# A change to a kernel

A Trainium2 kernel in Tile. Each change is traced through the code before it is run; then its result is given, and at the end why.

## The inputs

From the reference program:

~~~python
D_MODEL = 1024
BATCH = 1
SEQ = 4096
DEPTH = 1
DEC_BATCH = 1
DEC_SEQ = 32
PAST_LEN = 1024
CHUNK = 64
D_CONV = 512
CONV_A_WIDTH = 3
N_HEADS_GDN = 4
HEAD_DIM = 128
D_GDN = N_HEADS_GDN * HEAD_DIM
D_QKV = 3 * D_GDN
CONV_QKV_WIDTH = 4
D_MIX = D_CONV + D_GDN
PROJ_SIZES = (D_CONV, D_CONV, D_CONV, D_CONV, D_QKV, D_GDN, N_HEADS_GDN, N_HEADS_GDN)
D_PROJ = 4 * D_CONV + D_QKV + D_GDN + 2 * N_HEADS_GDN
RMS_EPS = 1e-6
L2_EPS = 1e-6
kernel_name = "hybrid_shortconv_gated_deltanet_stream_step"
_drawn_inputs = setup_inputs
def setup_inputs(seed: int = 0) -> dict:
    key = jax.random.key(seed)
    ks = jax.random.split(key, 16)
    f32 = jnp.float32
    x_prompt = jax.random.normal(ks[0], (BATCH, SEQ, D_MODEL), f32)
    x_sample = jax.random.normal(ks[1], (DEC_BATCH, DEC_SEQ, D_MODEL), f32)
    cache_conv_a = jax.random.normal(ks[2], (DEPTH, DEC_BATCH, CONV_A_WIDTH - 1, D_CONV), f32)
    cache_conv_qkv = jax.random.normal(ks[3], (DEPTH, DEC_BATCH, CONV_QKV_WIDTH - 1, D_QKV), f32)
    state_gdn = 0.1 * jax.random.normal(ks[4], (DEPTH, DEC_BATCH, N_HEADS_GDN, HEAD_DIM, HEAD_DIM), f32)
    ln_pre = 1.0 + 0.01 * jax.random.normal(ks[5], (DEPTH, D_MODEL), f32)
    w_in = jax.random.normal(ks[6], (DEPTH, D_MODEL, D_PROJ), f32) * D_MODEL ** -0.5
    conv_a_w = jax.random.normal(ks[7], (DEPTH, CONV_A_WIDTH, D_CONV), f32) * CONV_A_WIDTH ** -0.5
    conv_qkv_w = jax.random.normal(ks[8], (DEPTH, CONV_QKV_WIDTH, D_QKV), f32) * CONV_QKV_WIDTH ** -0.5
    a_log = jnp.log(jax.random.uniform(ks[9], (DEPTH, N_HEADS_GDN), f32, 1.0, 16.0))
    dt_bias = 0.1 * jax.random.normal(ks[10], (DEPTH, N_HEADS_GDN), f32)
    gdn_norm_w = 1.0 + 0.01 * jax.random.normal(ks[11], (DEPTH, HEAD_DIM), f32)
    w_out = jax.random.normal(ks[12], (DEPTH, D_MIX, D_MODEL), f32) * D_MIX ** -0.5
    ln_post = 1.0 + 0.01 * jax.random.normal(ks[13], (DEPTH, D_MODEL), f32)
    return {"x_prompt": x_prompt, "x_sample": x_sample,
            "cache_conv_a": cache_conv_a, "cache_conv_qkv": cache_conv_qkv, "state_gdn": state_gdn,
            "ln_pre": ln_pre, "w_in": w_in, "conv_a_w": conv_a_w, "conv_qkv_w": conv_qkv_w,
            "a_log": a_log, "dt_bias": dt_bias, "gdn_norm_w": gdn_norm_w,
            "w_out": w_out, "ln_post": ln_post}
def setup_inputs(seed=0):
    import zlib
    import numpy as np
    out = dict(_drawn_inputs(seed))
    spreads = {}
    factors = {'state_gdn': 25.52,
     'ln_pre': 3.383,
     'dt_bias': 4.901,
     'gdn_norm_w': 64.0,
     'ln_post': 42.063,
     'cache_conv_a': 4.179,
     'cache_conv_qkv': 3.889}
    for name, (base, spread) in spreads.items():
        noise = np.random.default_rng([zlib.crc32(name.encode()), seed]).standard_normal(out[name].shape)
        drawn = base * np.exp(spread * noise) if base else spread * noise
        out[name] = __import__('jax').numpy.asarray(drawn.astype(out[name].dtype))
    for name, factor in factors.items():
        out[name] = (out[name] * factor).astype(out[name].dtype)
    return out
~~~

## The kernel

This version passes the check below.

~~~python
import math
from contextlib import ExitStack
import concourse.bass as bass
import concourse.tile as tile
from concourse import mybir
from concourse._compat import with_exitstack
from concourse.masks import make_identity
F16 = mybir.dt.float16
BF16 = mybir.dt.bfloat16
F32 = mybir.dt.float32
I32 = mybir.dt.int32
AF = mybir.ActivationFunctionType
ALU = mybir.AluOpType
PSUM = bass.MemoryType.PSUM
DRAM = bass.MemoryType.DRAM
P = 128
D = 1024
KT = D // P
NH = 4
NB1 = 256
NB2 = 512
EPS = 1e-6
HS = 10
WS = 14
EXP_MASK = 0x7F800000
BIT = 1 << 23
def bc(ap, axis, n):
    shape = list(ap.shape)
    shape.insert(axis, n)
    return ap.unsqueeze(axis).to_broadcast(shape)
@with_exitstack
def hybrid_kernel(
    ctx: ExitStack,
    tc: tile.TileContext,
    x_prompt, x_sample, cache_conv_a, cache_conv_qkv, state_gdn, ln_pre, w_in,
    conv_a_w, conv_qkv_w, a_log, dt_bias, gdn_norm_w, w_out, ln_post,
    y_prompt, y_sample, nca_p, ncq_p, ngd_p, nca_s, ncq_s, ngd_s,
):
    nc = tc.nc
    V, G, A, T = nc.vector, nc.gpsimd, nc.scalar, nc.tensor
    SEQ = x_prompt.shape[1]
    NS = x_sample.shape[1]
    dma = nc.sync.dma_start
    x_p, x_s = x_prompt[0], x_sample[0]
    w_in, w_out = w_in[0], w_out[0]
    cp = ctx.enter_context(tc.tile_pool(name="cp", bufs=1))
    wp = ctx.enter_context(tc.tile_pool(name="wp", bufs=1))
    dp = ctx.enter_context(tc.tile_pool(name="dp", bufs=1, space=DRAM))
    def const(shape, dtype, name):
        return cp.tile(shape, dtype, tag=name, name=name)
    ident = const([P, P], F32, "ident")
    make_identity(nc, ident)
    tri = const([P, P], BF16, "tri")
    G.memset(tri, 1.0)
    G.affine_select(out=tri, in_=tri, pattern=[[1, P]], compare_op=ALU.is_ge, fill=0.0,
                    base=0, channel_multiplier=-1)
    rev = const([P, P], BF16, "rev")
    V.tensor_scalar(rev, tri, -1.0, 1.0, ALU.mult, ALU.add)
    hm = const([P, 1], F32, "hm")
    V.memset(hm[0:64], 1.0)
    V.memset(hm[64:128], 0.0)
    ctr = const([P, P + 1], BF16, "ctr")
    V.tensor_scalar(ctr[:, 0:P], tri, hm, None, ALU.subtract)
    V.tensor_scalar(ctr[:, P:P + 1], hm, -1.0, None, ALU.mult)
    ctr_s = const([NS, NS + 1], BF16, "ctrs")
    V.memset(ctr_s, 0.0)
    V.tensor_copy(ctr_s[:, 0:NS], tri[0:NS, 0:NS])
    ones16 = const([P, P], BF16, "ones16")
    V.memset(ones16, 1.0)
    one1 = const([1, 1], F32, "one1")
    V.memset(one1, 1.0)
    mneg = const([P, P], F32, "mneg")
    G.memset(mneg, 0.0)
    G.affine_select(out=mneg, in_=mneg, pattern=[[1, P]], compare_op=ALU.is_ge, fill=-1e4,
                    base=0, channel_multiplier=-1)
    lnp = const([P, KT], F32, "lnp")
    dma(lnp, ln_pre[0].rearrange("(k p) -> p k", p=P))
    nea = const([P, NH], F32, "nea")
    dma(nea, a_log[0:1, :].to_broadcast([P, NH]))
    A.activation(nea, nea, AF.Exp)
    V.tensor_scalar(nea, nea, -1.0, None, ALU.mult)
    dtb = const([P, NH], F32, "dtb")
    dma(dtb, dt_bias[0:1, :].to_broadcast([P, NH]))
    gwc = const([P, 1], F32, "gwc")
    dma(gwc, gdn_norm_w[0].rearrange("(p o) -> p o", o=1))
    usc = const([P, 32], F32, "usc")
    ug = const([P, 8], F32, "ug")
    cw = const([P, 4, 12], F32, "cw")
    ca = const([P, 3, 4], F32, "ca")
    def rsqrt(x, y, t):
        V.tensor_scalar(t.bitcast(I32), x.bitcast(I32), 1, None, ALU.logical_shift_right)
        V.tensor_scalar(y.bitcast(I32), t.bitcast(I32), -1, float(0x5F3759DF), ALU.mult, ALU.add)
        for _ in range(3):
            V.tensor_tensor(t, y, y, ALU.mult)
            V.scalar_tensor_tensor(t, t, -0.5, x, ALU.mult, ALU.mult)
            V.scalar_tensor_tensor(y, t, 1.5, y, ALU.add, ALU.mult)
    NB2P = SEQ // NB2
    hTd = [dp.tile([P, 2, KT, NB2], F16, tag=f"hTd{i}", name=f"hTd{i}") for i in range(NB2P)]
    hTd_s = dp.tile([P, 2, KT, NS], F16, tag="hTds", name="hTds")
    mgd = [dp.tile([P, NH, NB2], F32, tag=f"mgd{i}", name=f"mgd{i}") for i in range(NB2P)]
    mgd_s = dp.tile([P, NH, NS], F32, tag="mgds", name="mgds")
    wad = [dp.tile([P, 2, KT, P], F16, tag=f"wad{i}", name=f"wad{i}") for i in range(16)]
    blocks1 = [dict(s=1, n=NS, o=0, C=NS, first=True, last=True, id="s")]
    for i in range(SEQ // NB1):
        blocks1.append(dict(s=0, n=NB1, o=i * NB1, C=P, first=i == 0, last=i == SEQ // NB1 - 1, id=str(i)))
    blocks2 = [dict(s=1, n=NS, o=0, first=True, last=True, id="s")]
    for i in range(NB2P):
        blocks2.append(dict(s=0, n=NB2, o=i * NB2, first=i == 0, last=i == NB2P - 1, id=str(i)))
    def w_tile(slot, ct):
        hi = wp.tile([P, KT, P], F16, tag=f"wh{slot}", name=f"wh_{ct}")
        lo = wp.tile([P, KT, P], F16, tag=f"wl{slot}", name=f"wl_{ct}")
        return hi, lo
    W = {}
    wg = wp.tile([P, KT, 16], F16, tag="wg", name="wg")
    pp = ctx.enter_context(tc.tile_pool(name="pp", bufs=2, space=PSUM))
    def bank(tag, shape, nm):
        return pp.tile(shape, F32, tag=tag, bufs=1 if tag in "om" else 2, name=f"{tag}{nm}")
    early = ExitStack()
    late = ExitStack()
    pl = late.enter_context(tc.tile_pool(name="pl", bufs=1, side="right"))
    pe = early.enter_context(tc.tile_pool(name="pe", bufs=1, side="left"))
    def te(shape, dtype, tag, bufs=1, nm=""):
        return pe.tile(shape, dtype, tag=tag, bufs=bufs, name=f"{tag}{nm}")
    def tl(shape, dtype, tag, bufs=1, nm=""):
        return pl.tile(shape, dtype, tag=tag, bufs=bufs, name=f"{tag}{nm}")
    def prep(ct, hi, lo, c0, n, uout=None, urow_out=None):
        w = te([P, D], F32, "xt", 3, f"w{ct}").rearrange("p (k c) -> p k c", k=KT)[:, :, :n]
        dma(w, w_in[:, c0:c0 + n].rearrange("(k p) c -> p k c", p=P))
        V.tensor_tensor(w, w, bc(lnp, 2, n), ALU.mult)
        ab = te([P, D], BF16, "jb", 1, f"w{ct}").rearrange("p (k c) -> p k c", k=KT)[:, :, :n]
        A.activation(ab, w, AF.Abs)
        L = bank("g", [P, P], f"L{ct}")[:, :n]
        for k in range(KT):
            T.matmul(L, ones16, ab[:, k, :], start=k == 0, stop=k == KT - 1)
        e = te([P, P], I32, "we", 1, f"_{ct}")[:, :n]
        V.tensor_scalar(e.bitcast(F32), L, 2.0 ** -100, None, ALU.max)
        V.tensor_scalar(e, e, EXP_MASK, None, ALU.bitwise_and)
        s = te([P, P], I32, "wsc", 1, f"_{ct}")[:, :n]
        V.tensor_scalar(s, e, -1, float((254 + WS) * BIT), ALU.mult, ALU.add)
        V.tensor_tensor(w, w, bc(s.bitcast(F32), 1, KT), ALU.mult)
        A.activation(hi, w, AF.Copy)
        G.tensor_tensor(lo, w, hi, ALU.subtract)
        if urow_out is not None:
            V.tensor_scalar(urow_out.bitcast(I32), e, 1, float(-(WS + HS) * BIT), ALU.mult, ALU.add)
        else:
            u = te([1, P], I32, "wu", 1, f"_{ct}")
            V.tensor_scalar(u, e[0:1, :], 1, float(-(WS + HS) * BIT), ALU.mult, ALU.add)
            up = bank("g", [P, 1], f"u{ct}")
            T.matmul(up, u.bitcast(F32), one1, start=True, stop=True)
            V.tensor_copy(uout, up)
    order = {"exp": None, "silu": None}
    def queued(kind, fn):
        other = order["silu" if kind == "exp" else "exp"]
        if other is not None:
            with tc.issue_after(other):
                i = fn()
        else:
            i = fn()
        order[kind] = getattr(i, "ins", i)
    def xprep(b):
        n = b["n"]
        sfx = "s" if b["s"] else ""
        hi = te([P, KT, NS if b["s"] else NB1], F16, "hhi" + sfx, 1 if b["s"] else 2, b["id"])
        lo = te([P, KT, NS if b["s"] else NB1], F16, "hlo" + sfx, 1 if b["s"] else 2, b["id"])
        src = x_s if b["s"] else x_p
        for t0 in range(0, n, P):
            m = min(P, n - t0)
            nm = f"{b['id']}_{t0}"
            xt = te([P, D], F32, "xt", 3, nm)
            dma(xt[:m], src[b["o"] + t0:b["o"] + t0 + m, :])
            jb = te([P, D], BF16, "jb", 1, nm)
            ss = te([P, 3], F32, "xss", 2, nm)[:m]
            A.activation(jb[:m], xt[:m], AF.Square, accum_out=ss[:, 0:1])
            V.tensor_scalar(ss[:, 0:1], ss[:, 0:1], 2.0 ** (-2 * HS) / D, EPS * 2.0 ** (-2 * HS), ALU.mult, ALU.add)
            rsqrt(ss[:, 0:1], ss[:, 1:2], ss[:, 2:3])
            A.activation(xt[:m], xt[:m], AF.Copy, scale=ss[:, 1:2])
            for q in range(2):
                tp = bank("g", [P, 4, P], f"x{nm}_{q}")
                for k in range(4):
                    T.transpose(tp[:, k, :m], xt[:m, (4 * q + k) * P:(4 * q + k + 1) * P], ident[:m, :m])
                A.activation(hi[:, 4 * q:4 * q + 4, t0:t0 + m], tp[:, :, :m], AF.Copy)
                V.tensor_tensor(lo[:, 4 * q:4 * q + 4, t0:t0 + m], tp[:, :, :m],
                                hi[:, 4 * q:4 * q + 4, t0:t0 + m], ALU.subtract)
        if b["s"]:
            dma(hTd_s[:, 0], hi)
            dma(hTd_s[:, 1], lo)
        else:
            dst, o = hTd[b["o"] // NB2], b["o"] % NB2
            dma(dst[:, 0, :, o:o + n], hi)
            dma(dst[:, 1, :, o:o + n], lo)
        b["hi"], b["lo"] = hi, lo
    def gates(b):
        C = b["C"]
        nch = b["nch"] = b["n"] // C
        nr = nch * NH
        hi, lo = b["hi"], b["lo"]
        nm = b["id"]
        def small(shape, tag, dtype=F32, bufs=2):
            return (tl if tag in ("E3", "bl", "bls") else te)(shape, dtype, tag, bufs, nm)
        gp = bank("g", [P, 2, 16], f"gate{nm}")[:C, :nch]
        for c in range(nch):
            for k in range(KT):
                T.matmul(gp[:, c, :], hi[:, k, c * C:(c + 1) * C], wg[:, k, :], start=k == 0, stop=False)
            for k in range(KT):
                T.matmul(gp[:, c, 0:8], lo[:, k, c * C:(c + 1) * C], wg[:, k, 0:8], start=False, stop=k == KT - 1)
        g16 = small([P, 2, 16], "g16")[:C, :nch]
        V.tensor_copy(g16, gp)
        z = small([P, 2, 8], "gz")[:C, :nch]
        V.tensor_tensor(z, g16[:, :, 0:8], g16[:, :, 8:16], ALU.add)
        V.tensor_tensor(z, z, bc(ug[:C], 1, nch), ALU.mult)
        V.tensor_tensor(z[:, :, 0:4], z[:, :, 0:4], bc(dtb[:C], 1, nch), ALU.add)
        ex = small([P, 2, 8], "gex")[:C, :nch]
        V.scalar_tensor_tensor(ex[:, :, 0:4], z[:, :, 0:4], -1.0, z[:, :, 0:4], ALU.mult, ALU.min)
        V.tensor_scalar(ex[:, :, 4:8], z[:, :, 4:8], -1.0, None, ALU.mult)
        queued("exp", lambda: A.activation(ex, ex, AF.Exp))
        u = small([P, 2, 8], "gu")[:C, :nch]
        V.tensor_scalar(u, ex, 1.0, None, ALU.add)
        sp = small([P, 2, 4], "gsp")[:C, :nch]
        queued("exp", lambda: A.activation(sp, u[:, :, 0:4], AF.Ln))
        ru = small([P, 2, 8], "ru")[:C, :nch]
        V.reciprocal(ru, u)
        beta = small([P, 2, NH], "beta")[:C, :nch]
        V.tensor_copy(beta, ru[:, :, 4:8])
        V.scalar_tensor_tensor(u[:, :, 0:4], u[:, :, 0:4], 1.0, ex[:, :, 0:4], ALU.subtract, ALU.subtract)
        V.tensor_tensor(u[:, :, 0:4], u[:, :, 0:4], ru[:, :, 0:4], ALU.mult)
        V.tensor_tensor(sp, sp, u[:, :, 0:4], ALU.subtract)
        V.scalar_tensor_tensor(sp, z[:, :, 0:4], 0.0, sp, ALU.max, ALU.add)
        V.tensor_tensor(sp, sp, bc(nea[:C], 1, nch), ALU.mult)
        spf = sp.rearrange("p c h -> p (c h)")
        g3 = small([P, 3, 8], "g3", BF16)[:C, :, :nr]
        V.tensor_copy(g3[:, 0], spf)
        V.tensor_tensor(spf, spf, g3[:, 0], ALU.subtract)
        V.tensor_copy(g3[:, 1], spf)
        V.tensor_tensor(g3[:, 2], spf, g3[:, 1], ALU.subtract)
        cm = ctr if C == P else ctr_s
        cs = bank("g", [P, 512], f"cs{nm}")
        pc = cs[:C, 0:9 * nr].rearrange("p (t a e) -> p t a e", t=3, a=3)
        for t, m in enumerate((rev[:C, :C], tri[:C, :C], cm[:C, :C])):
            T.matmul(pc[:, t], m, g3, start=True, stop=True)
        prow = cs[:nr, 128:128 + C + 1]
        for a in range(3):
            T.matmul(prow, g3[:, a, :], cm[:C, :C + 1], start=a == 0, stop=a == 2)
        T.transpose(cs[:nr, 288:288 + C], beta.rearrange("p c h -> p (c h)"), ident[:C, :C])
        E3 = small([P, 4, 8], "E3", bufs=3)[:, :, :nr]
        V.tensor_reduce(E3[:C, 1:4], pc.rearrange("p t a e -> p t e a"), axis=mybir.AxisListType.X, op=ALU.add)
        row = small([8, P + 1], "row", bufs=1)[:nr, :C + 1]
        V.tensor_copy(row, prow)
        brow = small([8, P], "brow", bufs=1)[:nr, :C]
        V.tensor_copy(brow, cs[:nr, 288:288 + C])
        nb = C // 32
        gd = dp.tile([8, P + 1], F32, tag="gd", bufs=2, name=f"gd{nm}")[:nr, :C + 1]
        dma(gd, row)
        bd = dp.tile([8, P], F32, tag="bd", bufs=2, name=f"bd{nm}")[:nr, :C]
        dma(bd, brow)
        sfx = "s" if b["s"] else ""
        bl = small([P, 32], "bl" + sfx, bufs=1)
        if nr * nb < 32:
            V.memset(bl, 0.0)
        for g in range(4):
            dma(bl[32 * g:32 * g + nr * nb], bd.rearrange("r (b i) -> r b i", i=32))
        b["bl"] = bl
        b["gd"], b["E3"] = gd, E3
        E3v = E3.rearrange("p t (c h) -> p t c h", h=NH)
        b["egl"], b["ed"], b["e1"], b["beta"] = E3v[:, 0], E3v[:C, 1], E3v[:C, 2], beta
    def decays(b):
        C, nch, E3 = b["C"], b["nch"], b["E3"]
        nr = nch * NH
        sfx = "s" if b["s"] else ""
        gB = te([P, nr, C + 1], F32, "gB" + sfx, 1, b["id"])
        dma(gB, b["gd"].unsqueeze(0).to_broadcast([P, nr, C + 1]))
        V.tensor_tensor(E3[:, 0], gB[:, :, C - 1], gB[:, :, C], ALU.subtract)
        def exps():
            if C < P:
                A.activation(E3[:, 0], E3[:, 0], AF.Exp)
                return A.activation(E3[:C, 1:3], E3[:C, 1:3], AF.Exp)
            return A.activation(E3[:, 0:3], E3[:, 0:3], AF.Exp)
        queued("exp", exps)
        E = gB[:C, :, :C]
        for c in range(nch):
            for i in range(c * NH, (c + 1) * NH):
                V.scalar_tensor_tensor(E[:, i], E[:, i], E3[:C, 3, i:i + 1], mneg[:C, :C], ALU.subtract, ALU.min)
            queued("exp", lambda: A.activation(E[:, c * NH:(c + 1) * NH], E[:, c * NH:(c + 1) * NH], AF.Exp))
        b["E"] = E
    def proj(b, cts, nm):
        n = b["n"]
        pt = bank("pj", [P, 2, NB1], f"{b['id']}_{nm}")
        for i, ct in enumerate(cts):
            wh, wl = W[ct]
            for k in range(KT):
                T.matmul(pt[:, i, :n], wh[:, k, :], b["hi"][:, k, :n], start=k == 0, stop=False)
                T.matmul(pt[:, i, :n], wh[:, k, :], b["lo"][:, k, :n], start=False, stop=False)
                T.matmul(pt[:, i, :n], wl[:, k, :], b["hi"][:, k, :n], start=False, stop=k == KT - 1)
        return pt
    def qkv_pair(b, c0, dst):
        n = b["n"]
        pt = proj(b, (16 + c0, 17 + c0), f"c{c0}")
        u = te([P, 2, 3 + NB1], F32, "u", 2, f"{b['id']}_{c0}")
        V.tensor_copy(u[:, :, 0:3], b["hist"][:, c0:c0 + 2, :])
        A.activation(u[:, :, 3:3 + n], pt[:, :, :n], AF.Copy)
        V.tensor_copy(b["hist_new"][:, c0:c0 + 2, :], u[:, :, n:n + 3])
        for i in range(2):
            d = dst[:, i]
            V.tensor_scalar(d, u[:, i, 0:n], cw[:, 0, c0 + i:c0 + i + 1], None, ALU.mult)
            for j in range(1, 4):
                V.scalar_tensor_tensor(d, u[:, i, j:j + n], cw[:, j, c0 + i:c0 + i + 1], d, ALU.mult, ALU.add)
        queued("silu", lambda: A.activation(dst, dst, AF.Silu))
    def z_pair(b, c0):
        n = b["n"]
        pt = proj(b, (28 + c0, 29 + c0), f"z{c0}")
        for i in range(2):
            queued("silu", lambda: A.activation(b["zg"][:, c0 + i, :n], pt[:, i, :n], AF.Silu,
                                                scale=usc[:, 28 + c0 + i:29 + c0 + i]))
    def stage1(b, c):
        C = b["C"]
        qk = b["qk"]
        sl = slice(c * C, (c + 1) * C)
        ss = b["ss"]
        nm = f"{b['id']}_{c}"
        jk = te([P, P], BF16, "jk", 2, nm)
        for x in range(2):
            tp = bank("g", [P, NH, P], f"t{x}{nm}")
            for h in range(NH):
                T.transpose(tp[:C, h, :], qk[:, h, x, sl], ident)
            for h in range(NH):
                A.activation(jk[:C], tp[:C, h, :], AF.Square, accum_out=ss[:, c, x, h:h + 1])
            if x == 0:
                kd = tl([P, NH, P], F32, "kd", 4, nm)[:C]
                V.tensor_tensor(kd, tp[:C], bc(b["ed"][:, c], 2, P), ALU.mult)
                b["kd"].append(kd)
        M = tl([P, NH, P], F32, "M", 4, nm)[:C, :, :C]
        at = tl([P, NH, P], F32, "at", 4, nm)[:C]
        E = b["E"][:, c * NH:(c + 1) * NH]
        for g in range(2):
            gq = bank("g", [P, 2, 2, P], f"q{g}{nm}")[:C, :, :, :C]
            for h in range(2):
                T.matmul(gq[:, h], qk[:, 2 * g + h, 0, sl], qk[:, 2 * g + h, :, sl], start=True, stop=True)
            V.tensor_tensor(M[:, 2 * g:2 * g + 2], gq[:, :, 0], E[:, 2 * g:2 * g + 2], ALU.mult)
            V.tensor_tensor(at[:, 2 * g:2 * g + 2, :C], gq[:, :, 1], E[:, 2 * g:2 * g + 2], ALU.mult)
        b["M"].append(M)
        b["at"].append(at)
        for q in range(C // 32):
            s = slice(32 * q, 32 * q + 32)
            dma(b["lad"][c, :, q].rearrange("h j i -> j h i"), M[s, :, s])
    def rnorms(b):
        C, nch = b["C"], b["nch"]
        r = te([P, 2, 2, NH], F32, "r", 2, b["id"])[:C, :nch]
        rf = r.rearrange("p c x h -> p (c x h)")
        rt = te([P, 2, 2, NH], F32, "rt", 2, b["id"])[:C, :nch].rearrange("p c x h -> p (c x h)")
        sf = b["ss"].rearrange("p c x h -> p (c x h)")
        V.tensor_scalar(sf, sf, EPS, None, ALU.add)
        rsqrt(sf, rf, rt)
        sm = tl([P, 5, 2, NH], F32, "sm", 3, b["id"])[:C, :, :nch]
        rk, rq = r[:, :, 0], r[:, :, 1]
        br, nb_, nbe, cc, c2 = (sm[:, i] for i in range(5))
        V.tensor_tensor(br, b["beta"], rk, ALU.mult)
        V.scalar_tensor_tensor(nb_, br, -1.0, rk, ALU.mult, ALU.mult)
        V.tensor_tensor(nbe, nb_, b["e1"], ALU.mult)
        V.tensor_scalar(cc, rq, P ** -0.5, None, ALU.mult)
        V.scalar_tensor_tensor(c2, cc, 1.0 / P, cc, ALU.mult, ALU.mult)
        b.update(br=br, nb_=nb_, nbe=nbe, cc=cc, c2=c2)
    def subst(b):
        nb = b["C"] // 32
        nl = b["nch"] * NH * nb
        la = tl([P, 32, 32], F32, "la", 1, b["id"])
        lt = tl([P, 32, 8], F32, "lt", 1, b["id"])
        if nl < 32:
            G.memset(la, 0.0)
        for g in range(4):
            dma(la[32 * g:32 * g + nl], b["lad"].rearrange("c h q j i -> (c h q) j i"))
        rl = tl([P, 32], F32, "rl", 1, b["id"])
        V.tensor_scalar(rl, la.rearrange("p a b -> p (a b)")[:, ::33], EPS, None, ALU.add)
        V.reciprocal(rl, rl)
        V.tensor_tensor(rl, rl, b["bl"], ALU.mult)
        G.memset(lt, 0.0)
        for g in range(4):
            G.memset(lt.rearrange("p a b -> p (a b)")[32 * g:32 * g + 32, 64 * g:64 * g + 64:9], 1.0)
        G.tensor_tensor(la, la, bc(rl, 1, 32), ALU.mult)
        for j in range(31):
            r, w = 31 - j, min(j + 1, 8)
            tm = tl([P, 192], F32, "ltm", 1, f"{b['id']}_{j}")[:, :r * w].rearrange("p (r w) -> p r w", w=w)
            G.tensor_tensor(tm, bc(la[:, j, j + 1:32], 2, w), bc(lt[:, j, 0:w], 1, r), ALU.mult)
            G.tensor_tensor(lt[:, j + 1:32, 0:w], lt[:, j + 1:32, 0:w], tm, ALU.subtract)
        ltd = dp.tile([4, 32, 256], F32, tag="ltd", bufs=2, name=f"ltd{b['id']}")
        dma(ltd.rearrange("g l f -> (g l) f"), lt.rearrange("p a b -> p (a b)"))
        b["Tc"] = []
        for c in range(b["nch"]):
            tcl = te([P, NH, 32], F32, "Tcs", 1, "s") if b["s"] else tl([P, NH, 32], F32, "Tc", 2, f"{b['id']}_{c}")
            tcl = tcl[:b["C"]]
            src = ltd[:, c * NH * nb:(c + 1) * NH * nb].rearrange("g (h q) f -> g h (q f)", q=nb)
            src = src.rearrange("g h (p e) -> p h g e", e=8)
            for h in range(NH):
                dma(tcl[:, h].rearrange("p (g e) -> p g e", e=8), src[:, h])
            b["Tc"].append(tcl)
    NU = 2
    Us = [tl([P, NH, P], F32, f"U{i}") for i in range(NU)]
    for u in Us:
        G.memset(u, 0.0)
    ucount = [0]
    def merge(b, c):
        C = b["C"]
        nb = C // 32
        Tc, M, nb_ = b["Tc"][c], b["M"][c], b["nb_"]
        U = Us[ucount[0] % NU]
        ucount[0] += 1
        b["U"].append(U)
        for q in range(nb):
            s = slice(32 * q, 32 * q + 32)
            V.transpose(U[s, :, s], Tc[s])
        if nb == 1:
            return
        nm = f"{b['id']}_{c}"
        X = tl([P, NH, 32], F32, "X", 1, nm)
        pm = bank("m", [P, 512], nm)
        px = pm[:, 0:128].rearrange("p (h e) -> p h e", h=NH)
        pu = pm[:, 128:256].rearrange("p (h e) -> p h e", h=NH)
        pt = pm[0:64, 256:512].rearrange("p (h e) -> p h e", h=NH)
        py = pm[:, 0:256].rearrange("p (h e) -> p h e", h=NH)
        pv = pt
        for q in (0, 2):
            s0, s1 = slice(32 * q, 32 * q + 32), slice(32 * q + 32, 32 * q + 64)
            for h in range(NH):
                T.matmul(px[s1, h], M[s0, h, s1], Tc[s0, h], start=True, stop=True)
            V.tensor_tensor(X[s1], px[s1], bc(nb_[s1, c], 2, 32), ALU.mult)
        for q in (0, 2):
            s0, s1 = slice(32 * q, 32 * q + 32), slice(32 * q + 32, 32 * q + 64)
            for h in range(NH):
                T.matmul(pu[s0, h], X[s1, h], U[s1, h, s1], start=True, stop=True)
            A.activation(U[s0, :, s1], pu[s0], AF.Copy)
        for h in range(NH):
            T.transpose(pt[:, h], U[0:64, h, 0:64], ident[:64, :64])
        Y = tl([P, NH, 64], F32, "Y", 1, nm)
        T1 = Y[0:64]
        A.activation(T1, pt, AF.Copy)
        for h in range(NH):
            T.matmul(py[64:128, h], M[0:64, h, 64:128], T1[:, h], start=True, stop=True)
        V.tensor_tensor(Y[64:128], py[64:128], bc(nb_[64:128, c], 2, 64), ALU.mult)
        for h in range(NH):
            T.matmul(pv[:, h], Y[64:128, h], U[64:128, h, 64:128], start=True, stop=True)
        A.activation(U[0:64, :, 64:128], pv, AF.Copy)
    state = {}
    def rec_a(b, c):
        C = b["C"]
        nm = f"{b['id']}_{c}"
        sl = slice(c * C, (c + 1) * C)
        qk, v, U, kd = b["qk"], b["v"], b["U"][c], b["kd"][c]
        S = state[b["s"]]
        vt = bank("r", [P, NH, P], f"t{nm}")[:C]
        for h in range(NH):
            T.transpose(vt[:, h], v[:, h, sl], ident)
        R = tl([P, NH, P], F32, "R", 2, nm)[:C]
        for h in range(NH):
            A.activation(R[:, h], vt[:, h], AF.Copy, scale=b["br"][:, c, h:h + 1])
        pk = bank("r", [P, NH, P], f"k{nm}")[:C]
        for h in range(NH):
            T.matmul(pk[:, h], qk[:, h, 0, sl], S[:, h], start=True, stop=True)
        for h in range(NH):
            V.scalar_tensor_tensor(R[:, h], pk[:, h], b["nbe"][:, c, h:h + 1], R[:, h], ALU.mult, ALU.add)
        pq = bank("r", [P, NH, P], f"q{nm}")[:C]
        for h in range(NH):
            T.matmul(pq[:, h], qk[:, h, 1, sl], S[:, h], start=True, stop=True)
        o = tl([P, NH, P], F32, "o", 2, nm)[:C]
        for h in range(NH):
            A.activation(o[:, h], pq[:, h], AF.Copy, scale=b["e1"][:, c, h:h + 1])
        pv = bank("r", [P, NH, P], f"v{nm}")[:C]
        for h in range(NH):
            T.matmul(pv[:, h], U[:C, h, :C], R[:, h], start=True, stop=True)
        vn = tl([P, NH, P], F32, "vn", 1, nm)[:C]
        A.activation(vn, pv, AF.Copy)
        pS = bank("r", [P, NH, P], f"S{nm}")
        for h in range(NH):
            T.matmul(pS[:, h], kd[:, h], vn[:, h], start=True, stop=True)
        Sn = tl([P, NH, P], F32, "S", 3, nm)
        for h in range(NH):
            V.scalar_tensor_tensor(Sn[:, h], S[:, h], b["egl"][:, c, h:h + 1], pS[:, h], ALU.mult, ALU.add)
        state[b["s"]] = Sn
        b["rec"] = (o, vn)
    def rec_b(b, c):
        C = b["C"]
        nm = f"{b['id']}_{c}"
        sl = slice(c * C, (c + 1) * C)
        o, vn = b["rec"]
        po = bank("o", [P, NH, P], f"o{nm}")[:C]
        for h in range(NH):
            T.matmul(po[:, h], b["at"][c][:, h, :C], vn[:, h], start=True, stop=True)
        V.tensor_tensor(o, o, po, ALU.add)
        so = tl([P, 3, NH], F32, "so", 2, nm)[:C]
        jk = b["at"][c]
        for h in range(NH):
            A.activation(jk[:, h], o[:, h], AF.Square, accum_out=so[:, 0, h:h + 1])
        f = so[:, 1]
        V.tensor_tensor(so[:, 0], so[:, 0], b["c2"][:, c], ALU.mult)
        V.tensor_scalar(so[:, 0], so[:, 0], EPS, None, ALU.add)
        rsqrt(so[:, 0], f, so[:, 2])
        V.tensor_tensor(f, f, b["cc"][:, c], ALU.mult)
        V.tensor_tensor(o, o, bc(f, 2, P), ALU.mult)
        pm = bank("o", [P, NH, P], f"m{nm}")[:, :, :C]
        for h in range(NH):
            T.transpose(pm[:, h], o[:, h], ident[:C, :C])
        mg = b["zg"][:, :, sl]
        V.scalar_tensor_tensor(mg, pm, gwc, mg, ALU.mult, ALU.mult)
        if b["s"]:
            dma(mgd_s, mg)
        else:
            o0 = b["o"] + c * C
            dma(mgd[o0 // NB2][:, :, o0 % NB2:o0 % NB2 + C], mg)
    def setup_block(b):
        b["nch"] = b["n"] // b["C"]
        b["qk"] = tl([P, NH, 2, NB1], F32, "qk", 3, b["id"])
        b["v"] = tl([P, NH, NB1], F32, "v", 2, b["id"])
        b["zg"] = tl([P, NH, NB1], F32, "zg", 2, b["id"])
        b["hist_new"] = te([P, 12, 3], F32, "hist", 4, b["id"])
        b["ss"] = te([P, 2, 2, NH], F32, "ss", 2, b["id"])[:b["C"], :b["nch"]]
        nb = b["C"] // 32
        b["lad"] = dp.tile([2, NH, 4, 32, 32], F32, tag=f"lad{nb}", bufs=2, name=f"lad{b['id']}")[:b["nch"], :, :nb]
        b["kd"], b["M"], b["at"], b["U"] = [], [], [], []
    def prep_b(ct):
        W[ct] = w_tile(ct - 16, ct)
        prep(ct, W[ct][0], W[ct][1], ct * P, P, uout=usc[:, ct:ct + 1])
        if ct < 28:
            c = ct - 16
            V.tensor_tensor(cw[:, :, c], cw[:, :, c], usc[:, ct:ct + 1].to_broadcast([P, 4]), ALU.mult)
    wa_next = [0]
    def prep_a():
        ct = wa_next[0]
        if ct >= 16:
            return
        wa_next[0] += 1
        hl = te([P, D], F32, "xt", 3, f"wa{ct}").bitcast(F16).rearrange("p (x k c) -> p x k c", x=2, k=KT)
        prep(ct, hl[:, 0], hl[:, 1], ct * P, P, uout=usc[:, ct:ct + 1])
        dma(wad[ct], hl)
    def init_hist(b, ct):
        c = ct - 16
        inv = te([P, 1], I32, "inv", 2, f"{ct}")
        V.tensor_scalar(inv, usc[:, ct:ct + 1].bitcast(I32), -1, float(254 * BIT), ALU.mult, ALU.add)
        V.tensor_scalar(b["hist"][:, c], hq[:, :, c], inv.bitcast(F32), None, ALU.mult)
    def out_hist(b):
        ho = te([P, 3, 12], F32, "ho", 1, b["id"])
        V.tensor_tensor(ho.rearrange("p j c -> p c j"), b["hist_new"], bc(usc[:, 16:28], 2, 3), ALU.mult)
        hp = bank("g", [36, P], f"ho{b['id']}")
        T.transpose(hp, ho.rearrange("p j c -> p (j c)"), ident)
        hr = te([36, P], F32, "cst", 1, "hr" + b["id"])
        V.tensor_copy(hr, hp)
        dma((ncq_s if b["s"] else ncq_p)[0, 0].rearrange("j (c p) -> (j c) p", p=P), hr)
    def out_state(b):
        dma((ngd_s if b["s"] else ngd_p)[0, 0].rearrange("h k v -> k h v"), state[b["s"]])
    groups = [blocks1[0:2]] + [[b] for b in blocks1[2:]]
    smp = blocks1[0]
    xprep(smp)
    prep("g", wg[:, :, 0:8], wg[:, :, 8:16], 4096, 8, urow_out=ug)
    xprep(blocks1[1])
    cst = te([48, P], F32, "cst")
    dma(cst, conv_qkv_w[0].rearrange("j (c p) -> (j c) p", p=P))
    cps = bank("g", [P, 48], "cst")
    T.transpose(cps, cst, ident[:48, :48])
    V.tensor_copy(cw.rearrange("p j c -> p (j c)"), cps)
    cst2 = te([36, P], F32, "cst")
    dma(cst2, cache_conv_qkv[0, 0].rearrange("j (c p) -> (j c) p", p=P))
    cps2 = bank("g", [P, 36], "cst2")
    T.transpose(cps2, cst2, ident[:36, :36])
    hq = te([P, 3, 12], F32, "hq")
    V.tensor_copy(hq.rearrange("p j c -> p (j c)"), cps2)
    S0 = tl([P, NH, P], F32, "S", 3, "s0")
    dma(S0, state_gdn[0, 0].rearrange("h k v -> k h v"))
    state[1] = S0
    Z0 = tl([P, NH, P], F32, "S", 3, "z0")
    V.memset(Z0, 0.0)
    state[0] = Z0
    for b in groups[0]:
        gates(b)
        decays(b)
        b["hist"] = te([P, 12, 3], F32, "hist", 4, f"i{b['id']}")
    V.memset(blocks1[1]["hist"], 0.0)
    steps = [("k", 4), ("k", 6), ("q", 0), ("q", 2), ("v", 8), ("v", 10), ("z", 0), ("z", 2)]
    def finish(prevs, si):
        for p in prevs:
            n = p["nch"]
            if si == 0:
                merge(p, 0)
            elif si == 1:
                if n > 1:
                    merge(p, 1)
                rec_a(p, 0)
            elif si == 2:
                rec_b(p, 0)
                if n > 1:
                    rec_a(p, 1)
            elif si == 3:
                if n > 1:
                    rec_b(p, 1)
                if p["last"]:
                    out_state(p)
    prevs = []
    for gi, grp in enumerate(groups):
        for b in grp:
            setup_block(b)
            if gi:
                b["hist"] = groups[gi - 1][-1]["hist_new"]
        for si, (kind, c0) in enumerate(steps):
            if gi == 0:
                for c in (c0, c0 + 1):
                    ct = (28 if kind == "z" else 16) + c
                    prep_b(ct)
                    if kind != "z":
                        init_hist(smp, ct)
            for b in grp:
                n = b["n"]
                if kind == "z":
                    z_pair(b, c0)
                elif kind == "v":
                    qkv_pair(b, c0, b["v"][:, c0 - 8:c0 - 6, :n])
                else:
                    h0 = c0 % 4
                    qkv_pair(b, c0, b["qk"][:, h0:h0 + 2, 0 if kind == "k" else 1, :n])
            finish(prevs, si)
            if si == 2 and gi + 1 < len(groups):
                xprep(groups[gi + 1][0])
            if si in (4, 5):
                for b in grp:
                    if si - 4 < b["nch"]:
                        stage1(b, si - 4)
            if si == 5:
                for b in grp:
                    rnorms(b)
                    subst(b)
            if si == 3 and gi + 1 < len(groups):
                gates(groups[gi + 1][0])
            if si == 6 and gi >= 1 or si == 2 and gi == 4:
                prep_a()
        if gi + 1 < len(groups):
            decays(groups[gi + 1][0])
        for b in grp:
            if b["last"]:
                out_hist(b)
        prevs = grp
    while wa_next[0] < 16:
        prep_a()
    early.close()
    for si in range(4):
        finish(prevs, si)
    late.close()
    pe2 = ctx.enter_context(tc.tile_pool(name="pe2", bufs=1, side="left", reuse_waits="tile"))
    pl2 = ctx.enter_context(tc.tile_pool(name="pl2", bufs=1, side="right", reuse_waits="tile"))
    def t2(shape, dtype, tag, bufs=1, nm=""):
        return pe2.tile(shape, dtype, tag=tag, bufs=bufs, name=f"{tag}{nm}")
    def t3(shape, dtype, tag, bufs=1, nm=""):
        return pl2.tile(shape, dtype, tag=tag, bufs=bufs, name=f"{tag}{nm}")
    for a in range(4):
        for g in (2, 1, 0, 3):
            ct = 4 * g + a
            W[ct] = w_tile(ct, ct)
            dma(W[ct][0], wad[ct][:, 0])
            dma(W[ct][1], wad[ct][:, 1])
    csa = t2([12, P], F32, "csta")
    dma(csa, conv_a_w[0].rearrange("j (c p) -> (j c) p", p=P))
    cpa = bank("g", [P, 12], "cpa")
    T.transpose(cpa, csa, ident[:12, :12])
    uu = t2([P, 4], F32, "uu")
    V.tensor_tensor(uu, usc[:, 4:8], usc[:, 8:12], ALU.mult)
    inv = t2([P, 4], I32, "inva")
    V.tensor_scalar(inv, uu.bitcast(I32), -1, float(254 * BIT), ALU.mult, ALU.add)
    V.tensor_tensor(ca, cpa.rearrange("p (j c) -> p j c", c=4), bc(uu, 1, 3), ALU.mult)
    csa2 = t2([8, P], F32, "csta", 1, "2")
    dma(csa2, cache_conv_a[0, 0].rearrange("j (c p) -> (j c) p", p=P))
    cpa2 = bank("g", [P, 8], "cpa2")
    T.transpose(cpa2, csa2, ident[:8, :8])
    hsa = t2([P, 4, 2], F32, "hista", 4, "s")
    V.tensor_tensor(hsa.rearrange("p c j -> p j c"), cpa2.rearrange("p (j c) -> p j c", c=4),
                    bc(inv.bitcast(F32), 1, 2), ALU.mult)
    hza = t2([P, 4, 2], F32, "hista", 4, "z")
    V.memset(hza, 0.0)
    lnq = t3([P, D], F32, "lnq")
    woh = t3([P, KT, D], F16, "woh")
    wol = t3([P, KT, D], F16, "wol")
    rm = t3([P, KT], F32, "rm")
    def prep_out(m):
        w = t3([P, D], F32, "xr", 2, f"w{m}")
        dma(w, w_out[m * P:(m + 1) * P, :])
        jk = t3([P, D], F32, "y", 1, f"w{m}")
        L = t3([P, 1], F32, "woL", 2, f"{m}")
        A.activation(jk, w, AF.Abs, accum_out=L)
        e = t3([P, 2], I32, "woe", 2, f"{m}")
        V.tensor_scalar(L, L, 2.0 ** -100, None, ALU.max)
        V.tensor_scalar(e[:, 0:1], L.bitcast(I32), EXP_MASK, None, ALU.bitwise_and)
        V.tensor_scalar(e[:, 1:2], e[:, 0:1], -1, float((254 + WS) * BIT), ALU.mult, ALU.add)
        V.tensor_scalar(rm[:, m:m + 1].bitcast(I32), e[:, 0:1], 1, float(-WS * BIT), ALU.mult, ALU.add)
        V.tensor_scalar(w, w, e[:, 1:2].bitcast(F32), None, ALU.mult)
        A.activation(woh[:, m], w, AF.Copy)
        V.tensor_tensor(wol[:, m], w, woh[:, m], ALU.subtract)
    def a_start(b, i):
        n = b["n"]
        if b["s"]:
            hTs = t2([P, 2, KT, NB2], F16, "hT", 2, "s").rearrange("p x k n -> p (x k n)")
            b["hT"] = hTs[:, 0:2 * KT * NS].rearrange("p (x k n) -> p x k n", x=2, k=KT)
            dma(b["hT"], hTd_s)
            b["hist"] = hsa
        else:
            b["hT"] = t2([P, 2, KT, NB2], F16, "hT", 2, b["id"])
            dma(b["hT"], hTd[b["o"] // NB2])
            b["hist"] = hza if b["first"] else blocks2[i - 1]["hist_new"]
        b["hist_new"] = t2([P, 4, 2], F32, "hista", 4, b["id"])
        sfx = "s" if b["s"] else ""
        b["ma"] = []
        b["mg"] = None
    def a_tile(b, a):
        n = b["n"]
        hT = b["hT"]
        pts = []
        for g, tag in ((2, "pj"), (1, "pj"), (0, "g"), (3, "g")):
            pt = bank(tag, [P, NB2], f"a{b['id']}_{a}_{g}")[:, :n]
            wh, wl = W[4 * g + a]
            for k in range(KT):
                T.matmul(pt, wh[:, k], hT[:, 0, k, :n], start=k == 0, stop=False)
                T.matmul(pt, wh[:, k], hT[:, 1, k, :n], start=False, stop=False)
                T.matmul(pt, wl[:, k], hT[:, 0, k, :n], start=False, stop=k == KT - 1)
            pts.append(pt)
        pX, pC, pB, pZ = pts
        nm = f"{b['id']}_{a}"
        xs = t2([P, NB2], F32, "xs", 1, nm)[:, :n]
        A.activation(xs, pX, AF.Copy)
        cx = t2([P, 2 + NB2], F32, "cx", 1, nm)
        V.tensor_copy(cx[:, 0:2], b["hist"][:, a])
        V.tensor_tensor(cx[:, 2:2 + n], pC, xs, ALU.mult)
        V.tensor_copy(b["hist_new"][:, a], cx[:, n:n + 2])
        cv = xs
        V.tensor_scalar(cv, cx[:, 0:n], ca[:, 0, a:a + 1], None, ALU.mult)
        for j in (1, 2):
            V.scalar_tensor_tensor(cv, cx[:, j:j + n], ca[:, j, a:a + 1], cv, ALU.mult, ALU.add)
        V.scalar_tensor_tensor(cv, pB, usc[:, a:a + 1], cv, ALU.mult, ALU.mult)
        if b["s"]:
            y = t2([P, NS], F32, "mas", 4, nm)
        else:
            y = t2([P, NB2], F32, "ma", 5, nm)
        A.activation(y, pZ, AF.Silu, scale=usc[:, 12 + a:13 + a])
        V.tensor_tensor(y, cv, y, ALU.mult)
        b["ma"].append(y)
    def mix_pair(b):
        n = b["n"]
        if b["s"]:
            mg = t3([P, NH, NS], F32, "mgs", 1, "s")
            dma(mg, mgd_s)
        else:
            mg = t3([P, NH, NB2], F32, "mg", 1, b["id"])
            dma(mg, mgd[b["o"] // NB2])
        mix = b["ma"] + [mg[:, h] for h in range(NH)]
        ap_ = bank("r", [P, NB2], f"am{b['id']}")[:, :n]
        for i, m in enumerate((4, 5, 6, 7, 0, 1, 2, 3)):
            ab = t3([P, NB2], BF16, "mab", 2, f"{b['id']}_{m}")[:, :n]
            A.activation(ab, mix[m], AF.Abs, scale=rm[:, m:m + 1])
            T.matmul(ap_, ones16, ab, start=i == 0, stop=i == KT - 1)
        e = t3([P, NB2], I32, "me", 1, b["id"])[:, :n]
        V.tensor_scalar(e.bitcast(F32), ap_, 2.0 ** -100, None, ALU.max)
        V.tensor_scalar(e, e, EXP_MASK, None, ALU.bitwise_and)
        s = t3([P, NB2], I32, "msc", 1, b["id"])[:, :n]
        V.tensor_scalar(s, e, -1, float((254 + WS) * BIT), ALU.mult, ALU.add)
        V.tensor_scalar(e[0:1], e[0:1], 1, float(-WS * BIT), ALU.mult, ALU.add)
        nt = (n + P - 1) // P
        ip = bank("r", [P, 4], f"ip{b['id']}")
        for t in range(nt):
            m = min(P, n - t * P)
            T.matmul(ip[:m, t:t + 1], e[0:1].bitcast(F32)[:, t * P:t * P + m], one1, start=True, stop=True)
        iv = t3([P, 4], F32, "iv", 2, b["id"])
        V.tensor_copy(iv[:min(P, n), :nt], ip[:min(P, n), :nt])
        if b["s"]:
            mh, ml = (t3([P, KT, NS], F16, x, 1, "s") for x in ("mhs", "mls"))
        else:
            mh, ml = (t3([P, KT, NB2], F16, x, 1, b["id"]) for x in ("mh", "ml"))
        for m in range(KT):
            V.scalar_tensor_tensor(mix[m], mix[m], rm[:, m:m + 1], s.bitcast(F32), ALU.mult, ALU.mult)
            A.activation(mh[:, m], mix[m], AF.Copy)
            V.tensor_tensor(ml[:, m], mix[m], mh[:, m], ALU.subtract)
        b["pair"] = (mh, ml, iv)
    def out_tile(b, t):
        mh, ml, iv = b["pair"]
        src, dst = (x_s, y_sample[0]) if b["s"] else (x_p, y_prompt[0])
        m = min(P, b["n"] - t * P)
        r0 = b["o"] + t * P
        ts = slice(t * P, t * P + m)
        nm = f"{b['id']}_{t}"
        xt = t3([P, D], F32, "xr", 2, nm)[:m]
        dma(xt, src[r0:r0 + m, :])
        ss = t3([P, 4], F32, "oss", 2, nm)[:m]
        y = t3([P, D], F32, "y", 1, nm)[:m]
        ops = []
        for hf, tag in enumerate(("r", "om"[t % 2])):
            op = bank(tag, [P, 512], f"w{nm}")[:m]
            cs = slice(hf * 512, hf * 512 + 512)
            for k in range(KT):
                T.matmul(op, mh[:, k, ts], woh[:, k, cs], start=k == 0, stop=False)
                T.matmul(op, mh[:, k, ts], wol[:, k, cs], start=False, stop=False)
                T.matmul(op, ml[:, k, ts], woh[:, k, cs], start=False, stop=k == KT - 1)
            A.activation(y[:, cs], op, AF.Square, scale=iv[:m, t:t + 1], accum_out=ss[:, hf:hf + 1])
            ops.append(op)
        V.tensor_tensor(ss[:, 0:1], ss[:, 0:1], ss[:, 1:2], ALU.add)
        V.tensor_scalar(ss[:, 0:1], ss[:, 0:1], 1.0 / D, EPS, ALU.mult, ALU.add)
        rsqrt(ss[:, 0:1], ss[:, 1:2], ss[:, 2:3])
        V.tensor_tensor(ss[:, 1:2], ss[:, 1:2], iv[:m, t:t + 1], ALU.mult)
        for hf, op in enumerate(ops):
            cs = slice(hf * 512, hf * 512 + 512)
            V.scalar_tensor_tensor(y[:, cs], op, ss[:, 1:2], lnq[:m, cs], ALU.mult, ALU.mult)
        G.tensor_tensor(xt, y, xt, ALU.add)
        dma(dst[r0:r0 + m, :], xt)
    def out_conv_a(b):
        ho = t2([P, 2, 4], F32, "hoa", 1, b["id"])
        V.tensor_tensor(ho.rearrange("p j c -> p c j"), b["hist_new"], bc(uu, 2, 2), ALU.mult)
        hp = bank("g", [8, P], f"hoa{b['id']}")
        T.transpose(hp, ho.rearrange("p j c -> p (j c)"), ident)
        hr = t2([8, P], F32, "csta", 1, "hr" + b["id"])
        V.tensor_copy(hr, hp)
        dma((nca_s if b["s"] else nca_p)[0, 0].rearrange("j (c p) -> (j c) p", p=P), hr)
    def out_block(b):
        for t in range((b["n"] + P - 1) // P):
            out_tile(b, t)
    sb, pb = blocks2[0], blocks2[1:]
    a_start(sb, 0)
    for a in range(4):
        a_tile(sb, a)
    out_conv_a(sb)
    dma(lnq, ln_post[0:1, :].to_broadcast([P, D]))
    a_start(pb[0], 1)
    for a in range(4):
        a_tile(pb[0], a)
    for m in range(KT):
        prep_out(m)
    mix_pair(sb)
    out_block(sb)
    for i, b in enumerate(pb):
        mix_pair(b)
        if i + 1 < len(pb):
            a_start(pb[i + 1], i + 2)
            a_tile(pb[i + 1], 0)
        out_block(b)
        if i + 1 < len(pb):
            for a in range(1, 4):
                a_tile(pb[i + 1], a)
        else:
            out_conv_a(b)
_INS = ["x_prompt", "x_sample", "cache_conv_a", "cache_conv_qkv", "state_gdn", "ln_pre", "w_in",
        "conv_a_w", "conv_qkv_w", "a_log", "dt_bias", "gdn_norm_w", "w_out", "ln_post"]
def _outs(seq, dec):
    return [
        ((1, seq, D), "float32"), ((1, dec, D), "float32"),
        ((1, 1, 2, 512), "float32"), ((1, 1, 3, 1536), "float32"), ((1, 1, NH, P, P), "float32"),
        ((1, 1, 2, 512), "float32"), ((1, 1, 3, 1536), "float32"), ((1, 1, NH, P, P), "float32"),
    ]
def kernel(**inputs):
    import numpy as _np
    import concourse.bacc as _bacc
    from concourse.bass_utils import run_bass_kernel_spmd as _run
    nc = _bacc.Bacc("TRN2", target_bir_lowering=False, num_devices=1)
    arrays, args = {}, []
    for name in _INS:
        a = _np.ascontiguousarray(inputs[name])
        arrays[f"in_{name}_dram"] = a
        args.append(nc.dram_tensor(f"in_{name}_dram", a.shape, mybir.dt.from_np(a.dtype), kind="ExternalInput").ap())
    outs = _outs(inputs["x_prompt"].shape[1], inputs["x_sample"].shape[1])
    for i, (shape, dtype) in enumerate(outs):
        args.append(nc.dram_tensor(f"out_{i}_dram", shape, mybir.dt.from_np(_np.dtype(dtype)), kind="ExternalOutput").ap())
    with tile.TileContext(nc, schedule_with_timeline_sim=True) as tc:
        hybrid_kernel(tc, *args)
    r = _run(nc, [arrays], core_ids=[0])
    return tuple(r.results[0][f"out_{i}_dram"] for i in range(len(outs)))
~~~

## The check

Each version is built for the chip and then run in the instruction-level simulator with its race detector on. The run must end, and the outputs must be finite and agree with the reference within bounds. A version can fail by a data race, a semaphore race, a deadlock, NaN or inf, wrong values, a read of memory that it has not written, or a refusal by the build. The simulator fills memory that was never written with NaN and refuses most reads of bytes that still belong to an earlier tile. Tile gives a tile its slot at its first write; tiles of one tag take their slots in the order in which the code first writes them, while other ready work may be reordered; a deadlock over slots is found when the kernel is built.

## Change 1, to the kernel above

~~~diff
--- before.py
+++ after.py
@@ -126,10 +126,11 @@
     def prep(ct, hi, lo, c0, n, uout=None, urow_out=None):
         w = te([P, D], F32, "xt", 3, f"w{ct}").rearrange("p (k c) -> p k c", k=KT)[:, :, :n]
         dma(w, w_in[:, c0:c0 + n].rearrange("(k p) c -> p k c", p=P))
-        V.tensor_tensor(w, w, bc(lnp, 2, n), ALU.mult)
+        first = ct == "g" or ct >= 16
+        (G if first else V).tensor_tensor(w, w, bc(lnp, 2, n), ALU.mult)
         ab = te([P, D], BF16, "jb", 1, f"w{ct}").rearrange("p (k c) -> p k c", k=KT)[:, :, :n]
         A.activation(ab, w, AF.Abs)
-        L = bank("g", [P, P], f"L{ct}")[:, :n]
+        L = bank("r" if first else "m", [P, P], f"L{ct}")[:, :n]
         for k in range(KT):
             T.matmul(L, ones16, ab[:, k, :], start=k == 0, stop=k == KT - 1)
         e = te([P, P], I32, "we", 1, f"_{ct}")[:, :n]
@@ -139,13 +140,13 @@
         V.tensor_scalar(s, e, -1, float((254 + WS) * BIT), ALU.mult, ALU.add)
         V.tensor_tensor(w, w, bc(s.bitcast(F32), 1, KT), ALU.mult)
         A.activation(hi, w, AF.Copy)
-        G.tensor_tensor(lo, w, hi, ALU.subtract)
+        (V if first and ct != "g" and ct % 2 else G).tensor_tensor(lo, w, hi, ALU.subtract)
         if urow_out is not None:
             V.tensor_scalar(urow_out.bitcast(I32), e, 1, float(-(WS + HS) * BIT), ALU.mult, ALU.add)
         else:
             u = te([1, P], I32, "wu", 1, f"_{ct}")
             V.tensor_scalar(u, e[0:1, :], 1, float(-(WS + HS) * BIT), ALU.mult, ALU.add)
-            up = bank("g", [P, 1], f"u{ct}")
+            up = bank("o" if first else "m", [P, 1], f"u{ct}")
             T.matmul(up, u.bitcast(F32), one1, start=True, stop=True)
             V.tensor_copy(uout, up)
     order = {"exp": None, "silu": None}
@@ -546,8 +547,9 @@
     groups = [blocks1[0:2]] + [[b] for b in blocks1[2:]]
     smp = blocks1[0]
     xprep(smp)
-    prep("g", wg[:, :, 0:8], wg[:, :, 8:16], 4096, 8, urow_out=ug)
+    prep_b(20)
     xprep(blocks1[1])
+    prep_b(21)
     cst = te([48, P], F32, "cst")
     dma(cst, conv_qkv_w[0].rearrange("j (c p) -> (j c) p", p=P))
     cps = bank("g", [P, 48], "cst")
@@ -565,9 +567,8 @@
     Z0 = tl([P, NH, P], F32, "S", 3, "z0")
     V.memset(Z0, 0.0)
     state[0] = Z0
+    prep("g", wg[:, :, 0:8], wg[:, :, 8:16], 4096, 8, urow_out=ug)
     for b in groups[0]:
-        gates(b)
-        decays(b)
         b["hist"] = te([P, 12, 3], F32, "hist", 4, f"i{b['id']}")
     V.memset(blocks1[1]["hist"], 0.0)
     steps = [("k", 4), ("k", 6), ("q", 0), ("q", 2), ("v", 8), ("v", 10), ("z", 0), ("z", 2)]
@@ -596,10 +597,15 @@
             if gi:
                 b["hist"] = groups[gi - 1][-1]["hist_new"]
         for si, (kind, c0) in enumerate(steps):
+            if gi == 0 and si == 4:
+                for b in grp:
+                    gates(b)
+                    decays(b)
             if gi == 0:
                 for c in (c0, c0 + 1):
                     ct = (28 if kind == "z" else 16) + c
-                    prep_b(ct)
+                    if ct not in W:
+                        prep_b(ct)
                     if kind != "z":
                         init_hist(smp, ct)
             for b in grp:
~~~

### Trace

1. The hunks, in order.
- `prep`, hunk 1: `first = ct == "g" or ct >= 16`. The multiply `w * bc(lnp, 2, n)` moves to GpSimd when `first`. `L` moves from PSUM tag "g" to "r" (first) or "m".
- `prep`, hunk 2: the subtract into `lo` moves to VectorE for odd `ct >= 16`. `up` moves from "g" to "o" (first) or "m".
- Setup: `prep("g", ...)` is replaced by `prep_b(20)` after `xprep(smp)`; `prep_b(21)` follows `xprep(blocks1[1])`. These touch `W`, `usc[:, 20:22]`, `cw[:, :, 4:6]`, tags xt, jb, we, wsc, wu, wh4, wl4, wh5, wl5.
- `prep("g", ...)` now stands after `state[0] = Z0`; `gates(b)` and `decays(b)` leave the setup loop.
- Main loop: `gates` and `decays` of group 0 run at `si == 4`; `prep_b(ct)` is skipped when `ct in W`.

2. Are the moved operands legal? `G.tensor_tensor(w, w, bc(lnp, 2, n))` has `w` from pool `pe` and `lnp` from `cp`, both SBUF and fp32, so GpSimd touches no PSUM. `lnp` is loaded by `dma(lnp, ...)` at the top. `V.tensor_tensor(lo, w, hi)` has SBUF inputs that both start at partition 0, and an F16 SBUF output. The expression `first and ct != "g" and ct % 2` stops at `ct != "g"` for the string, and `ct == "g" or ct >= 16` stops before comparing the string with 16. No Python error arises.

3. PSUM banks. `bank` gives bufs 1 for a tag `in "om"` and 2 otherwise: g 2, pj 2, r 2, m 1, o 1, in all 8 banks. No tag is new. `L` is [128,128] fp32, 512 bytes per partition, and `up` is 4 bytes; both are below the 2048-byte tiles these tags already hold.

4. Slot cycling of the new tag uses. For `first`, `L` in "r" is read once by `V.tensor_scalar(e.bitcast(F32), L, ...)` and `up` in "o" once by `V.tensor_copy(uout, up)`. All first preps run before or in group 0, where `prevs = []`, so `rec_a` and `rec_b` hold no r or o tile. For `prep_a`, `L` and `up` share the one "m" slot. `L`'s only reader precedes `up = bank("m", ...)` in the code, so `up` can take the slot. `pm` of `merge` is written and last read inside `merge` (si 0 and 1), while `prep_a` runs at si 6 or si 2. No cycle forms on m.

5. Who writes `cw` before its first read? `prep_b` ends with
`V.tensor_tensor(cw[:, :, c], cw[:, :, c], usc[:, ct:ct + 1].to_broadcast([P, 4]), ALU.mult)` for `ct < 28`, `c = ct - 16`. For ct 20 and 21, c is 4 and 5. `cw = const([P, 4, 12], F32, "cw")` has no initialiser. Its filling write is `V.tensor_copy(cw.rearrange("p j c -> p (j c)"), cps)`, after `cst` is loaded and transposed. In the changed order the calls run: `xprep(smp)`, `prep_b(20)`, `xprep(blocks1[1])`, `prep_b(21)`, then `cst`, `cps`, and the copy into `cw`. A search of `xprep` and `prep` finds no write to `cw`. So `prep_b(20)` reads `cw[:, 0:4, 4]`, 4 elements on each of 128 partitions, which no earlier instruction wrote.

6. Can the scheduler move the copy ahead? Tile draws dependencies from trace order: the multiply reads and writes `cw[:, :, 4]`, and the later copy writes all 48 columns, so the copy waits on the multiply. The multiply is also the tile's first write and the point at which it gets its slot. The order is therefore fixed on every schedule: read of unwritten bytes first, fill afterwards. Pool `cp` has one tile per tag, so the bytes are fresh, never written, and not an earlier tile's.

7. What follows from the read. Should the run go past the read, the multiply would yield NaN in `cw[:, :, 4]` and `cw[:, :, 5]` from the NaN fill. The copy then overwrites all of `cw` with the raw `conv_qkv_w`, so the NaN would not survive to `qkv_pair`. At gi 0, si 0 (`("k", 4)`, ct 20 and 21) `if ct not in W` is false, so the scaling is never redone. Columns 4 and 5 stay unscaled by `usc`.

8. Size of that error, should the run go past the read. `s` carries 2^(14−E) and `usc` 2^(E−24), E the exponent of the column's L1 sum. With |w·lnp| near 0.8·3.38/32 = 0.085 over 1024 rows, L is about 87 and E = 6, so `usc` = 2^−18. The k convolution of heads 0 and 1 is then 2^18 too large before `AF.Silu`, near 10^6, which acts as a ReLU at that scale. Squares near 10^12 over 128 elements are finite in fp32, and the l2 normalisation brings k back to unit length with the wrong direction. Outputs would be finite and wrong. This comes after the read of step 5.

9. `init_hist(smp, ct)` still runs for 20 and 21 and reads `usc[:, 20:22]`, written by the early `prep_b`, and `hq`, written in the setup. Both precede it.

10. The moved `gates` and `decays`. `wg` and `ug` are written by `prep("g")` before the loop. `stage1` at si 4 reads `b["ed"]` and `b["E"]`, set at the head of si 4; `rnorms` at si 5 reads `beta` and `e1`. The order of `gates` calls becomes block "1" (si 3), then "s" and "0" (si 4).

11. Slots under that order. `bl` has bufs 1, with tag "bl" for both "1" and "0". Block 1 writes it at gi 0, si 3, and its reader is `subst` of block 1 at gi 1, si 5. Block 0's `bl` is written at gi 0, si 4, needs the same slot, and feeds `subst(b0)` at gi 0, si 5. `subst(b1)` needs the single `la` and `rl` slots, first written by `subst(b0)`, whose `V.tensor_tensor(rl, rl, b["bl"])` waits for block 0's `bl`. So `bl0` waits on the release of `bl1`, which waits on `subst(b1)`'s multiply, which waits on `rl1`, which waits on the release of `rl0`, which waits on `bl0`. That is a closed cycle.

12. `beta` (bufs 2) shows the same: tiles "1", "s", "0" in that order. Tile "0" can take the slot of "s" once `rnorms(s)` has read it, so this one is not certain. The `bl` cycle needs no such choice, as there is one slot.

13. Weighing. Three faults stand: the slot cycle on `bl` and `rl` (step 11), the unwritten read of `cw` (steps 5 and 6), and the unscaled weights (step 8). Tiles of one tag are first written in code order, so the cycle holds on every schedule, and a deadlock over slots is found when the kernel is built, before the simulator reaches the `cw` read. The forecast is a deadlock reported at build.

Verdict before the run: it deadlocks (chance of passing: 1 in 100).

### Result

The version deadlocked.

~~~text
DeadlockException: Deadlock detected!
Tile bl0_1380 (needed by I-1381, InstDMACopy from kernel.py::261) is waiting for a slot of tag 'bl' of pool 'pl' (bufs=1); all of that tag's slots are held by bl1_1217.
Tile lt1_3454 (needed by I-3463, InstMemset from kernel.py::375) is waiting for a slot of tag 'lt' of pool 'pl' (bufs=1); all of that tag's slots are held by lt0_2045.
Tile la1_3453 (needed by I-3455, InstDMACopy from kernel.py::370) is waiting for a slot of tag 'la' of pool 'pl' (bufs=1); all of that tag's slots are held by la0_2044.
Tile u3_4_4906 (needed by I-4907, InstTensorCopy from kernel.py::299) is waiting for a slot of tag 'u' of pool 'pe' (bufs=2); all of that tag's slots are held by u2_10_4515, u2_8_4416.
Tile v2_3720 (needed by I-4420, InstTensorScalarPtr from kernel.py::304) is waiting for a slot of tag 'v' of pool 'pl' (bufs=2); all of that tag's slots are held by v0_365, v1_2507.
If the tiles on a line above must be live at the same time, raise bufs= for their tag or give some of them another tag.
  line 864, in kernel: with tile.TileContext(nc, schedule_with_timeline_sim=True) as tc:
~~~

## Trying a fix

Step 11 found the cycle: bl0_1380 waits for the slot of bl1_1217, while la1_3453 and lt1_3454, written in `subst` of block 1 before rl1, wait for la0_2044 and lt0_2045. Group 0's `gates` must precede block 1's. Steps 5 to 7's `cw` order is mended too.

~~~diff
--- before.py
+++ after.py
@@ -548,7 +548,4 @@
     smp = blocks1[0]
     xprep(smp)
-    prep_b(20)
-    xprep(blocks1[1])
-    prep_b(21)
     cst = te([48, P], F32, "cst")
     dma(cst, conv_qkv_w[0].rearrange("j (c p) -> (j c) p", p=P))
@@ -556,4 +553,7 @@
     T.transpose(cps, cst, ident[:48, :48])
     V.tensor_copy(cw.rearrange("p j c -> p (j c)"), cps)
+    prep_b(20)
+    xprep(blocks1[1])
+    prep_b(21)
     cst2 = te([36, P], F32, "cst")
     dma(cst2, cache_conv_qkv[0, 0].rearrange("j (c p) -> (j c) p", p=P))
@@ -598,5 +598,5 @@
                 b["hist"] = groups[gi - 1][-1]["hist_new"]
         for si, (kind, c0) in enumerate(steps):
-            if gi == 0 and si == 4:
+            if gi == 0 and si == 3:
                 for b in grp:
                     gates(b)
~~~

At the head of step 3 the `gates` order is s, 0, 1 again, so bl0 is freed by `subst` of block 0 before bl1 needs the slot. `cw` is filled before columns 4 and 5 are scaled, once. No tag grows. The remaining risk is another slot or queue order around `xprep` of block 1, which now precedes group 0's `gates`; its two `hhi` and `hlo` slots suffice, so a pass is likely. Chance of passing: 88 in 100.

The patched version passed the check.

The run confirms both changes together; neither ran alone, and nothing ran on a chip. The patch cures the fault but places group 0's `gates` one step earlier than the change did. "must precede" is too strong: a second `bl` slot is another possible cure, untried. `lt1` is not written "before rl1": `G.memset(lt, 0.0)` follows the `rl` lines. Nor is `bl0` freed "before bl1 needs the slot": `bl1` waits for it.

## Why change 1 failed

The deciding rule comes from the check: tiles of one tag are first written in code order. A single slot is held until its tile's last use. In the original kernel, `gates` of block 0 ran in the setup, ahead of block 1's call at `si == 3`, so the tile of the block that `subst` takes first also held the slot first.

On a chip. The build stops while the instructions are being ordered, so no program exists and nothing reaches a chip.

The trace in hindsight. Step 11 decided it, with the right cause: it closed the loop through `rl`; the message shows it through `la`, whose load comes before the `rl` lines, with the same two `subst` calls waiting on each other. Step 13 rightly ranked the build deadlock above the `cw` read. One phrase of step 11 is loose: the sample block's `subst` writes `la` and `rl` before block 0's does, but it reads tag "bls" and releases them, so the cycle stands as traced.

The `cw` fault of steps 5 to 8 follows from the printed order but was not run, since the build stopped first; the patched version does not have it. Step 12's "shows the same" is too strong: `beta` is not among the waits the message lists, and step 12 itself names the slot that "s" frees. Step 8's magnitudes were estimates, not run.

To carry over. When a change moves the call that first writes a tile for one block, list the first writes of that tag across blocks in the new code order and compare them with its `bufs`. Check that the holder's last use does not need, through any chain of waits, a slot that only the waiting block can free.
